# A change to a kernel

A Trainium2 kernel in raw Bass. Each change is traced through the code before it is run; then its result is given, and at the end why.

## The inputs

From the reference program:

~~~python
D_MODEL = 1024
BATCH = 1
SEQ = 256
DEPTH = 1
HEAD_DIM = 64
DIL_GROUPS = ((128, 1), (512, 4), (2048, 16))
DIL_HEADS_PER_GROUP = 4
DIL_HEADS = DIL_HEADS_PER_GROUP * len(DIL_GROUPS)
DIL_OUT = DIL_HEADS_PER_GROUP * HEAD_DIM
SB_HEADS = 8
SB_OUT = SB_HEADS * HEAD_DIM
ROPE_THETA = 500000.0
ROPE_DIMS = HEAD_DIM // 4
Q_BLOCK = 128
N_EXPERTS = 32
TOP_K = 4
D_EXPERT = D_MODEL
SWIGLU_ALPHA = 1.702
SWIGLU_LIMIT = 7.0
MOE_BLOCK = 256
NORM_EPS = 1e-6
NEG_INF = -1e30
IN_COLS = 3 * DIL_HEADS * HEAD_DIM + 3 * SB_HEADS * HEAD_DIM + 2 * D_MODEL
kernel_name = "hybrid_dilated_stickbreaking_moe_layer"
_drawn_inputs = setup_inputs
def setup_inputs(seed: int = 0) -> dict:
    key = jax.random.key(seed)
    ks = jax.random.split(key, 24)
    def normal(k, shape, scale):
        return jax.random.normal(k, shape, jnp.float32) * scale
    L, D, E, F = DEPTH, D_MODEL, N_EXPERTS, D_EXPERT
    positions = (jnp.arange(SEQ, dtype=jnp.int32)[None, :]
                 + jax.random.randint(ks[2], (BATCH, 1), 0, 4096, dtype=jnp.int32))
    return {
        "x": normal(ks[0], (BATCH, SEQ, D), 1.0),
        "c": normal(ks[1], (BATCH, D), 1.0),
        "positions": positions,
        "ada_w": normal(ks[3], (L, D, 6 * D), D ** -0.5),
        "ada_b": normal(ks[4], (L, 6 * D), 0.01),
        "norm_mix_pre": 1.0 + normal(ks[5], (L, D), 0.05),
        "norm_mix_post": 1.0 + normal(ks[6], (L, D), 0.05),
        "norm_ffn_pre": 1.0 + normal(ks[7], (L, D), 0.05),
        "norm_ffn_post": 1.0 + normal(ks[8], (L, D), 0.05),
        "w_in": normal(ks[9], (L, D, IN_COLS), D ** -0.5),
        "w_branch_a": normal(ks[10], (L, DIL_OUT, D), DIL_OUT ** -0.5),
        "w_branch_b": normal(ks[11], (L, SB_OUT, D), SB_OUT ** -0.5),
        "w_out": normal(ks[12], (L, D, D), D ** -0.5),
        "w_router": normal(ks[13], (L, D, E), D ** -0.5),
        "b_router": normal(ks[14], (L, E), 0.01),
        "w_up": normal(ks[15], (L, E, D, 2 * F), D ** -0.5),
        "b_up": normal(ks[16], (L, E, 2 * F), 0.01),
        "w_down": normal(ks[17], (L, E, F, D), F ** -0.5),
        "b_down": normal(ks[18], (L, E, D), 0.01),
    }
def setup_inputs(seed=0):
    import zlib
    import numpy as np
    out = dict(_drawn_inputs(seed))
    spreads = {}
    factors = {'b_up': 8.0, 'b_down': 8.0}
    for name, (base, spread) in spreads.items():
        noise = np.random.default_rng([zlib.crc32(name.encode()), seed]).standard_normal(out[name].shape)
        drawn = base * np.exp(spread * noise) if base else spread * noise
        out[name] = __import__('jax').numpy.asarray(drawn.astype(out[name].dtype))
    for name, factor in factors.items():
        out[name] = (out[name] * factor).astype(out[name].dtype)
    return out
~~~

## The kernel

This version passes the check below. Parts that the changes do not touch are left out, as marked.

~~~python
from contextlib import ExitStack
import numpy as np
import concourse.bass as bass
from concourse import mybir
ALU = mybir.AluOpType
ACT = mybir.ActivationFunctionType
F32 = mybir.dt.float32
I32 = mybir.dt.int32
AX_X = mybir.AxisListType.X
ds = bass.ds
P = 128
D = 1024
KT = D // P
T = 256
TT = T // P
# ... lines 16 to 26 left out
E = 32
# ... lines 28 to 30 left out
LIMIT, ALPHA = 7.0, 1.702
# ... lines 32 to 34 left out
CW = 512
DQ = D // 4
# ... lines 37 to 62 left out
C_ID = 0
C_EPS = C_ID + P
# ... lines 65 to 67 left out
C_ONE, C_LE, C_GE, C_ST, C_NG, C_IOTA = (C_FIRST + i * P for i in range(6))
# ... lines 69 to 74 left out
C_W = C_NUM + 1
# ... lines 76 to 89 left out
    for tt in range(TT):
# ... lines 91 to 117 left out
    def add(self, name, bank):
        self.place[name] = (bank, self.count[bank])
        self.count[bank] += 1
    def bank(self, name):
        return self.place[name][0]
    def wait_free(self, eng, name):
        b, n = self.place[name]
        if not isinstance(n, int) or n > 0:
            eng.wait_ge(self.free[b], n)
    def wait_full(self, eng, name):
        b, n = self.place[name]
        eng.wait_ge(self.full[b], n + 1)
    def wait_read(self, eng, name):
        b, n = self.place[name]
        eng.wait_ge(self.free[b], n + 1)
def layer_kernel(nc, a, out):
    ctx = ExitStack()
    with ctx:
        def sb(name, width, dt=F32, rows=P):
            return ctx.enter_context(nc.sbuf_tensor(name, [rows, width], dt))
        def sem(name):
            return ctx.enter_context(nc.semaphore(name))
        ring = sb("ring", RING * KT * CW)
        cst = sb("cst", C_W)
        x_res = sb("x_res", TT * D)
        hT = sb("hT", KT * T)
        area = sb("area", TT * D + 14848)
# ... lines 145 to 151 stand in the diff
        cols = sb("cols", R_N)
        mod = sb("mod", 48)
        small = sb("small", 96)
# ... lines 155 to 161 stand in the diff
        small_rows = arena[0:R_N, 14592:14592 + P]
        ident = cst[:, C_ID:C_ID + P]
        ones = cst[:, C_ONE:C_ONE + P]
        tri_le = cst[:, C_LE:C_LE + P]
        tri_ge = cst[:, C_GE:C_GE + P]
        iota = cst[:, C_IOTA:C_IOTA + T]
# ... lines 168 to 170 left out
        def chunk(g, width=CW, kt=KT):
            return slot(g)[:, 0:kt * width].rearrange("p (k n) -> p k n", k=kt)
        x3 = x_res[:, :].rearrange("p (t d) -> p t d", t=TT)
        kept = xn[:, :].rearrange("p (b n) -> p b n", n=CW)
        xn3 = xn[:, :].rearrange("p (t d) -> p t d", t=TT)
        hT3 = hT[:, :].rearrange("p (k t) -> p k t", k=KT)
        def region(at, shape):
            n = int(np.prod(shape))
            v = arena[:, at:at + n]
            if len(shape) == 2:
                v = v.rearrange("p (x y) -> p x y", x=shape[0])
            elif len(shape) == 3:
                v = v.rearrange("p (x y z) -> p x y z", x=shape[0], y=shape[1])
            return v
# ... lines 185 to 192 left out
        merged = region(5632, (KT, T))
# ... lines 194 to 199 left out
        S = region(10240, (TT, T))
        Sg = region(10752, (2, TT * P))
        GT = region(11264, (2, T))
        xw = region(11776, (8, T))
        pick = yaT[:, :].rearrange("p (c m) -> p c m", c=4)
        lg = region(13824, (8, TT * E))
        posm = region(14336, (TT, E + 1))
        gate = region(14336 + 2 * (E + 1), (TT, E + 1))
        top = region(14336 + 4 * (E + 1), (TT, 8))
# ... lines 209 to 214 stand in the diff
        gain1 = region(2048, (D,))
        gain2 = region(3072, (D,))
        def junk(tt):
            return arena[:, 8192 + tt * D:8192 + (tt + 1) * D]
        psum = ctx.enter_context(nc.psum_tensor("psum", [P, 8 * 512], F32))
        ps = [psum[:, b * 512:(b + 1) * 512] for b in range(8)]
        acc4 = psum[:, 0:4 * 512].rearrange("p (c t n) -> p c t n", c=4, t=TT)
        bank_full = [sem(f"bank_full{b}") for b in range(8)]
        bank_free = [sem(f"bank_free{b}") for b in range(8)]
        slot_full = [sem(f"slot_full{s}") for s in range(RING)]
        ld_cst, ld_rows, ld_x, ld_pos, ld_small = map(sem, (
            "ld_cst", "ld_rows", "ld_x", "ld_pos", "ld_small"))
        xn_ready, ec_ready, silu_ready, ang_ready, rope_ready = map(sem, (
            "xn_ready", "ec_ready", "silu_ready", "ang_ready", "rope_ready"))
        rot_done, pick_ready, sb_na, sb_e, sb_ln = map(sem, (
            "rot_done", "pick_ready", "sb_na", "sb_e", "sb_ln"))
        sb_sp, sb_l, sb_w, dl_max, dl_exp = map(sem, (
            "sb_sp", "sb_l", "sb_w", "dl_max", "dl_exp"))
        dl_p, sig_ready, merged_ready, x1_ready = map(sem, (
            "dl_p", "sig_ready", "merged_ready", "x1_ready"))
        x1n_ready, sel_ready, lexp_ready, lmax_ready, gate_ready = map(sem, (
# ... lines 236 to 242 stand in the diff
            "rms_ready", "sq_ready"))
        up_full, dn_full, dn_read, ht_full, ht_read, gt_full, gt_read, xg_full, xg_read = map(sem, (
            "up_full", "dn_full", "dn_read", "ht_full", "ht_read", "gt_full", "gt_read",
            "xg_full", "xg_read"))
        ada_sum, sum_zero, ld_bias = map(sem, ("ada_sum", "sum_zero", "ld_bias"))
        ld_gain = [sem("ld_gain1"), sem("ld_gain2")]
        up_tile = [sem(f"up_tile{i}") for i in range(KT)]
        dn_tile = [sem(f"dn_tile{i}") for i in range(FT // 2)]
        up_used, dn_used = sem("up_used"), sem("dn_used")
        xe_full, xe_read = sem("xe_full"), sem("xe_read")
        spilled, restored = sem("spilled"), sem("restored")
        chain = sem("chain")
# ... lines 255 to 285 left out
        un = Units(bank_full, bank_free)
# ... lines 287 to 313 left out
        un.add("grow1a", 6)
        un.add("grow1b", 7)
        un.add("ada_b", 1)
# ... lines 317 to 332 stand in the diff
        released = {}
        for name, unit in [(f"ada{m}", f"ar{m}") for m in range(4)] + [("sbq", "sbq1"), ("sbk", "sbk1"),
                           ("sbv", "sbv1"), ("qk0", "qk01"), ("qk1", "qk11"), ("qk2", "qk21"), ("va0", "va01"),
                           ("va1", "va1"), ("gate0", "g1"), ("gate1", "g3"), ("gate2", "g5"), ("gate3", "g7"),
                           ("wa", "br7"), ("wb", "br7"), ("wo0", "y10"), ("wo1", "y11")]:
# ... lines 338 to 348 left out
        def class_at(eng, e):
            return eng.value_load(order_i[0:1, ds(E + 1 + e, 1)], min_val=0, max_val=NC - 1)
        def by_class(eng, cls, body, tag, root):
            only = [eng.engine]
            nc.br_cmp(cls, 0, f"{tag}_near", f"{tag}_rare1", "IS_EQ", engines=only)
            for k in range(1, NC):
                nc.switch_bb(f"{tag}_rare{k}", parent=root)
                if k < NC - 1:
                    nc.br_cmp(cls, k, f"{tag}_far{k}", f"{tag}_rare{k + 1}", "IS_EQ", engines=only)
                else:
                    nc.br(f"{tag}_far{k}", engines=only)
            with nc.body(f"{tag}_near", parent=root, valid_engines=only):
                body(0)
                nc.br(f"{tag}_done", engines=only)
            nc.switch_bb(f"{tag}_done", parent=root)
            def others():
                for k in range(1, NC):
                    with nc.body(f"{tag}_far{k}", parent=root, valid_engines=only):
                        body(k)
                        nc.br(f"{tag}_done", engines=only)
                    yield k
            return others()
# ... lines 371 to 387 left out
        def _(sp):
            rows = small_rows
            for r, name, count in ((R_C, "c", KT), (R_ADAB, "ada_b", 48), (R_G, "norm_mix_pre", KT),
                                   (R_G + KT, "norm_mix_post", KT), (R_G + 2 * KT, "norm_ffn_pre", KT),
                                   (R_G + 3 * KT, "norm_ffn_post", KT)):
                sp.dma_start(rows[r:r + count, :], a[name][0].rearrange("(k p) -> k p", p=P)).then_inc(ld_rows, 16)
            sp.dma_start(cst[:, 0:C_FIRST], a["cst"][:, 0:C_FIRST]).then_inc(ld_cst, 16)
            sp.dma_start(x3, a["x"][0].rearrange("(t p) d -> p t d", p=P)).then_inc(ld_x, 16)
            for g, (src, kt, width) in enumerate(front):
                if g >= RING:
                    sp.wait_ge(*released[names[g - RING]])
                sp.dma_start(chunk(g, width, kt), src).then_inc(slot_full[g % RING], 16)
# ... lines 400 to 414 left out
            sp.wait_ge(order_ready, 1)
# ... lines 416 to 429 left out
            for tt in range(TT):
                sp.wait_ge(out_ready, 2 * (tt + 1))
                sp.dma_start(out[0, tt * P:(tt + 1) * P, :], xn3[:, tt, :]).then_inc(stored, 16)
            sp.wait_ge(stored, 16 * TT)
        @block.tensor
        def _(pe):
            def arrived(name):
                g = where[name]
                pe.wait_ge(slot_full[g % RING], 16 * (g // RING + 1))
                return g
            def fill(name, steps):
# ... lines 441 to 443 left out
                ins.then_inc(bank_full[un.bank(name)], 1)
            def turn(name, pairs):
                un.wait_free(pe, name)
                for o, i_, idn in pairs:
                    ins = pe.transpose(o, i_, idn)
                ins.then_inc(bank_full[un.bank(name)], 1)
            def bank(name):
                return ps[un.bank(name)]
# ... lines 452 to 461 left out
            def ada_part(unit, ms, rows_sb):
                def rows(m):
# ... lines 464 to 481 left out
                columns(len(ms) - 1, ms[-1]).then_inc(bank_full[un.bank(unit)], 1)
# ... lines 483 to 492 left out
            for n in ("sbq", "sbk"):
                g = arrived(n)
                for m in range(2):
                    steps = chan_unit(f"{n}{m}", chunk(g), 2 * m)
                    if n == "sbq" and m == 0:
                        un.wait_free(pe, "sbq0")
                        for k in range(KT - 1):
                            if k % 2 == 0:
                                un.wait_read(pe, f"hT{k // 2}")
                            pe.matmul(steps[k][0], steps[k][1], steps[k][2], start=k == 0, stop=False,
                                      skip_group_check=True)
# ... lines 504 to 527 left out
            def sb_out(h):
# ... lines 529 to 537 left out
                if h % 2:
                    ins.then_inc(bank_full[un.bank(name)], 1)
# ... lines 540 to 569 left out
            for i in range(SLOTS):
# ... lines 571 to 600 left out
                if i % 2:
                    ins.then_inc(bank_full[un.bank(name)], 1)
            def spread(unit, rows_, half):
                fill(unit, [(bank(unit)[:, :], ones, rows_[:, half * CW:(half + 1) * CW], True, True)])
            pe.wait_ge(ada_sum, 2)
            spread("grow1a", grow, 0)
            spread("grow1b", grow, 1)
            pe.wait_ge(ada_sum, 6)
# ... lines 609 to 614 left out
            ins.then_inc(bank_full[1], 1)
# ... lines 616 to 624 left out
                              ybT[:, k * T:(k + 1) * T], k == 0, k == 3) for k in range(4)])
            def y_unit(tt, dh):
                w = chunk(arrived(f"wo{dh}"))
# ... lines 628 to 662 stand in the diff
                            (ps[3][:, tt * E:(tt + 1) * E], cst[0:1, C_ONE:C_ONE + P], b_router_sb[0:1, :],
                             False, True)]])
            turn_back(1)
            pe.wait_ge(sel_ready, 1)
            sel = lg[:, 2, :]
            fill("rank", [(ps[1][:, 0:E], tri_le, sel[:, 0:E], True, True),
                          (ps[1][:, E:2 * E], ones, sel[:, 0:E], True, False),
# ... lines 670 to 691 stand in the diff
                    for tt in range(TT):
                        ins = pe.matmul(ps[EXTRA_BANKS[k][i]][:, kk * n:(kk + 1) * n],
                                        h2[:, tt, (per * i + kk) * P:(per * i + kk + 1) * P],
                                        S[:, tt, P:P + n], start=(tt == 0), stop=(tt == 1), skip_group_check=True)
                ins.then_inc(xe_full, 1)
            def gathers(banks, i):
                for kk in range(4 * i, 4 * i + 4):
                    for tt in range(TT):
                        ins = pe.matmul(ps[banks[i]][:, kk % 4 * P:(kk % 4 + 1) * P],
# ... lines 701 to 714 stand in the diff
                two = SPILLED[k] > 0
                acts = MAX_U * e + MAX_U - n_u
                turns = MAX_T * e + MAX_T - n_t
                for count, missing in ((up_full, MAX_U - n_u), (ht_full, MAX_T - n_t), (dn_full, MAX_D - n_d),
                                       (xe_full, MAX_X - len(EXTRA_BANKS[k]))):
                    if missing:
                        pe.sem_inc(count, missing)
# ... lines 722 to 783 left out
                pe.wait_ge(s_ready, e + 2)
# ... lines 785 to 805 left out
                for kk in range(FT):
                    if kk % 2 == 0:
                        pe.wait_ge(dn_tile[kk // 2], 16 * e + 16)
                    for p, (G, _) in enumerate(passes):
                        M, W = P // G, D // G
                        q, of = down_tiles(k, p)[kk]
# ... lines 812 to 825 left out
                for p, (G, _) in enumerate(passes):
                    for q in range(4 // G):
                        for tt in range(TT):
                            for g in range(G):
                                r = slice(g * P // G, (g + 1) * P // G)
                                ins = pe.matmul(acc4[:, g * 4 // G + q, tt, :], GT[r, p, tt * P:(tt + 1) * P],
# ... lines 832 to 837 stand in the diff
            for tt in range(TT):
                act.dma_start(pos_i[:, tt:tt + 1], a["positions"][0, tt * P:(tt + 1) * P].rearrange(
                    "(p o) -> p o", o=1)).then_inc(ld_pos, 16)
            act.wait_ge(ld_x, 16)
            n_sq = [0]
            def root_mean_square(src, tt, dst, junk):
                n_sq[0] += 1
                act.activation(junk, src, ACT.Square, accum_out=small[:, dst + tt:dst + tt + 1]).then_inc(sq_ready, 1)
                act.wait_ge(sq_ready, n_sq[0])
                act.activation(small[:, dst + tt:dst + tt + 1], small[:, dst + tt:dst + tt + 1], ACT.Sqrt,
                               scale=1.0 / D, bias=cst[:, C_EPS:C_EPS + 1]).then_inc(rms_ready, 1)
# ... lines 849 to 851 left out
            un.wait_read(act, "rows")
            act.activation(small[:, 8:16], cols[:, R_C:R_C + KT], ACT.Exp, scale=-1.0).then_inc(ec_ready, 1)
            act.wait_ge(ang_ready, 1)
            act.activation(rope[:, 4 * 16:6 * 16], rope[:, 2 * 16:4 * 16], ACT.Sin).then_inc(rope_ready, 1)
            def copy_out(name, dst, src=None):
                un.wait_full(act, name)
                b = ps[un.bank(name)]
                ins = act.activation(dst, b[:, :] if src is None else src, ACT.Copy)
                ins.then_inc(bank_free[un.bank(name)], 1)
            def two(ap):
                return ap.rearrange("p a b -> p (a b)")
            def ada_rows(ms, to):
                for m in ms:
                    copy_out(f"ar{m}", to[:, m % 2 * CW:(m % 2 + 1) * CW])
            ada_rows(range(4), grow)
            act.dma_start(cst[:, C_FIRST:], a["cst"][:, C_FIRST:]).then_inc(ld_cst, 16)
            act.dma_start(bup[:, :], a["b_up"][0].rearrange("e (c n) -> (e c) n", c=4)).then_inc(ld_small, 16)
# ... lines 869 to 875 stand in the diff
                copy_out(f"sbq{m}", two(sbT[:, 2 * m:2 * m + 2, :]))
            for m in range(2):
                copy_out(f"sbk{m}", two(sbT[:, 4 + 2 * m:6 + 2 * m, :]))
            for tt in range(TT):
                copy_out(f"sbv{tt}", vtok[:, tt, DIL_W:DIL_W + SB_W])
            def sb_exp(h):
# ... lines 882 to 884 left out
                act.activation(sbw[:, h % 2, :], sbw[:, 2 + h % 2, :], ACT.Ln, bias=1.0).then_inc(sb_ln, 1)
# ... lines 886 to 892 left out
            for h in range(SB_H + 2):
                if h < len(dil):
                    n, tt, c = dil[h]
                    dst = qk[:, tt, c * CW:(c + 1) * CW] if c < 3 else vtok[:, tt, 0:CW]
# ... lines 897 to 907 left out
            act.dma_start(gain1, a["norm_mix_post"][0:1, :].broadcast_to([P, D])).then_inc(ld_gain[0], 16)
            def gate_copy(n):
                copy_out(f"g{n}", two(gates[:, 2 * n:2 * n + 2, :]))
            for i in range(SLOTS):
                act.wait_ge(dl_max, i + 1)
                act.activation(prob[:, 0:NG * P], prob[:, 0:NG * P], ACT.Exp, bias=small[:, 26:27], scale=SCALE,
                               accum_out=small[:, 28:29]).then_inc(dl_exp, 1)
                act.activation(prob[:, NG * P:], prob[:, NG * P:], ACT.Exp, bias=small[:, 27:28], scale=SCALE,
                               accum_out=small[:, 29:30]).then_inc(dl_exp, 1)
# ... lines 917 to 920 left out
                if i % 2:
                    p = i // 2
                    copy_out(f"dlo{p}", yaT[:, p * T:(p + 1) * T], ps[un.bank(f"dlo{p}")][:, 0:T])
            act.dma_start(gain2, a["norm_ffn_post"][0:1, :].broadcast_to([P, D])).then_inc(ld_gain[1], 16)
            un.wait_read(act, "g7")
            for q in range(4):
                act.activation(two(gates[:, 4 * q:4 * q + 4, :]), two(gates[:, 4 * q:4 * q + 4, :]),
# ... lines 928 to 940 stand in the diff
                               bias=small[:, 50 + tt:51 + tt]).then_inc(lexp_ready, 1)
# ... lines 942 to 948 stand in the diff
                                      ps[EXTRA_BANKS[k][i]][:, 0:per * n].rearrange("p (k t) -> p k t", k=per),
                                      ACT.Copy)
            def tokens_out(banks, i):
                act.activation(XT[:, 4 * i:4 * i + 4, 0:P], ps[banks[i]][:, :].rearrange("p (k t) -> p k t", k=4),
                               ACT.Copy).then_inc(xg_read, 1)
# ... lines 954 to 960 stand in the diff
                act.wait_ge(gt_full, e + 1)
                act.sem_inc(sg_ready, MAX_U - n_u) if n_u < MAX_U else None
                if len(EXTRA_BANKS[k]) < MAX_X:
                    act.sem_inc(xe_read, MAX_X - len(EXTRA_BANKS[k]))
                if not SPILLED[k]:
                    act.sem_inc(spilled, 1)
                act.activation(GT[:, 0:len(passes), :],
                               ps[7][:, 0:len(passes) * T].rearrange("p (c t) -> p c t", t=T), ACT.Copy).then_inc(gt_read, 1)
# ... lines 969 to 971 left out
                if SPILLED[k]:
                    act.wait_ge(acc_done, e + 1)
                    for j in range(SPILLED[k]):
                        ins = act.activation(kept[:, j, :], ps[3 - j], ACT.Copy)
                    ins.then_inc(spilled, 1)
                for u, (_, _, w, _, _) in enumerate(units):
                    act.wait_ge(g_ready, MAX_U * e + MAX_U - n_u + u + 1)
                    act.activation(xw[:, 4 + u % 2, 0:w // 2], xw[:, u % 2, 0:w // 2], ACT.Sigmoid,
                                   scale=ALPHA).then_inc(sg_ready, 1)
# ... lines 981 to 986 stand in the diff
            for tt in range(TT):
                root_mean_square(acc4[:, :, tt, :], tt, 46, junk(tt).rearrange("p (c n) -> p c n", c=4))
        @block.vector
        def _(v):
            n_chain = [0]
            def link(ins):
                n_chain[0] += 1
                ins.then_inc(chain, 1)
                v.wait_ge(chain, n_chain[0])
            def rstd(dst, n):
                v.wait_ge(rms_ready, 2 * n)
                link(v.reciprocal(dst, dst))
            un.wait_full(v, "rows")
            ins = v.tensor_copy(cols[:, :], ps[7][:, 0:R_N])
            ins.then_inc(bank_free[7], 1)
            un.wait_read(v, "rows")
# ... lines 1003 to 1006 left out
            v.sem_inc(xn_ready, 1)
# ... lines 1008 to 1035 left out
            v.sem_inc(ang_ready, 1)
            def mod_part(unit, m0, m1):
                un.wait_full(v, unit)
                ins = v.tensor_tensor(mod[:, m0:m1], ps[un.bank(unit)][:, 0:m1 - m0], cols[:, m0:m1], ALU.add)
                ins.then_inc(bank_free[un.bank(unit)], 1)
# ... lines 1041 to 1047 left out
            for q in range(4):
# ... lines 1049 to 1053 left out
                ins.then_inc(bank_free[q], 1)
            def blocks(ap):
                return ap[:, 0:P], ap[:, T:TRI]
            def sum_step(m, k, first):
# ... lines 1058 to 1066 left out
                if k == KT - 1:
                    v.sem_inc(ada_sum, 1)
            v.memset(grow[:, :], 0.0).then_inc(sum_zero, 1)
            def sb_first(h):
# ... lines 1071 to 1075 left out
                v.tensor_scalar(zs, z, SCALE, None, ALU.mult).then_inc(bank_free[un.bank(f"z{h}")], 1)
# ... lines 1077 to 1080 left out
            def sb_second(h):
# ... lines 1082 to 1087 left out
                v.sem_inc(sb_sp, 1)
            def sb_third(h):
# ... lines 1090 to 1092 left out
                ins.then_inc(bank_free[un.bank(f"c{h}")], 1)
# ... lines 1094 to 1097 left out
                v.sem_inc(sb_l, 1)
# ... lines 1099 to 1127 left out
            v.sem_inc(rot_done, 1)
            for i in range(SLOTS):
# ... lines 1130 to 1134 left out
                ins = v.tensor_tensor_reduce(out=prob[:, 0:TRI], in0=ps[2][:, 0:TRI], in1=cst[:, c:c + TRI],
                                             scale=1.0, scalar=-3e38, op0=ALU.add, op1=ALU.max,
                                             accum_out=small[:, 24:25])
                ins.then_inc(bank_free[2], 1)
# ... lines 1139 to 1142 left out
                ins.then_inc(bank_free[3], 1)
                un.wait_read(v, f"s{i}1")
                un.wait_full(v, f"s{i}2")
                ins = v.tensor_tensor_reduce(out=prob[:, TRI + 2 * T:TRI + 3 * T], in0=ps[4][:, 0:T],
                                             in1=cst[:, c + TRI + 2 * T:c + TRI + 3 * T], scale=1.0,
                                             scalar=small[:, 30:31], op0=ALU.add, op1=ALU.max,
                                             accum_out=small[:, 25:26])
                ins.then_inc(bank_free[4], 1)
# ... lines 1151 to 1153 left out
                v.sem_inc(dl_max, 1)
# ... lines 1155 to 1158 left out
                v.sem_inc(dl_p, 1)
# ... lines 1160 to 1164 left out
            for m in range(KT):
# ... lines 1166 to 1169 left out
                ins.then_inc(bank_free[un.bank(f"br{m}")], 1)
# ... lines 1171 to 1173 left out
            v.sem_inc(merged_ready, 1)
            un.wait_full(v, "dlo1")
            v.memset(row2, 0.0).then_inc(sum_zero, 1)
            def gate_rows(n, gain):
                v.wait_ge(ld_gain[n - 1], 16)
                for dh, unit in enumerate((f"grow{n}a", f"grow{n}b")):
                    un.wait_full(v, unit)
                    ins = v.tensor_tensor(grow[:, dh * CW:(dh + 1) * CW], ps[un.bank(unit)],
                                          gain[:, dh * CW:(dh + 1) * CW], ALU.mult)
                    ins.then_inc(bank_free[un.bank(unit)], 1)
                un.wait_read(v, f"grow{n}a")
                un.wait_read(v, f"grow{n}b")
            mod_part("ada_b", 24, 40)
            scale_cols(72, 32, 2)
            gate_rows(1, gain1)
            v.wait_ge(ld_bias, 32)
# ... lines 1190 to 1219 stand in the diff
            ins.then_inc(bank_free[3], 1)
            un.wait_read(v, "logit")
            for tt in range(TT):
                ins = v.max(top[:, tt, :], logit[:, tt * E:(tt + 1) * E])
            link(ins)
            link(v.tensor_scalar(small[:, 50:52], top[:, :, 0:1].rearrange("p a b -> p (a b)"), -1.0, None, ALU.mult))
            v.sem_inc(lmax_ready, 1)
# ... lines 1227 to 1232 left out
            v.sem_inc(sel_ready, 1)
# ... lines 1234 to 1244 left out
            v.sem_inc(gate_ready, 1)
            un.wait_full(v, "rank")
            for tt in range(TT):
                ins = v.tensor_tensor(lg[:, 4, tt * E:(tt + 1) * E], ps[1][:, tt * E:(tt + 1) * E],
                                      sel[:, tt * E:(tt + 1) * E], ALU.mult)
            ins = v.tensor_copy(lg[:, 5, 0:E], ps[1][:, 2 * E:3 * E])
# ... lines 1251 to 1268 stand in the diff
                        ins = v.tensor_scalar(Sg[:, p, tt * P:(tt + 1) * P], slots,
                                              {0: posm, 64: posm64, P: posm2}[t0][:, tt, ds(e, 1)],
# ... lines 1271 to 1280 stand in the diff
            link(v.scalar_tensor_tensor(out=key, in0=iota[:, 0:E], scalar=-1.0 / E, in1=count, op0=ALU.mult, op1=ALU.add))
            link(v.memset(key[:, 0:1], 2.0 * T))
            link(v.tensor_tensor(own, key[0:E, :], number_id, ALU.mult))
            link(v.tensor_reduce(key_col, own, AX_X, ALU.add))
            link(v.tensor_scalar(own, key[0:E, :], key_col, None, ALU.is_ge))
            link(v.tensor_reduce(rank, own, AX_X, ALU.add))
# ... lines 1287 to 1298 stand in the diff
                base = MAX_U * e + MAX_U - n_u
                for count, missing in ((g_ready, MAX_U - n_u), (m_ready, MAX_U - n_u), (act_ready, MAX_U - n_u),
                                       (ht_read, MAX_T - n_t), (dn_read, MAX_D - n_d),
                                       (restored, 0 if SPILLED[k] else 1)):
                    if missing:
                        v.sem_inc(count, missing)
# ... lines 1305 to 1313 left out
                def finish(u):
# ... lines 1315 to 1317 left out
                    v.tensor_tensor(xw[:, 6 + u % 2, 0:h], xw[:, u % 2, 0:h], xw[:, 4 + u % 2, 0:h],
                                    ALU.mult).then_inc(m_ready, 1)
                    v.wait_ge(m_ready, base + u + 1)
                    v.scalar_tensor_tensor(out=hid[:, p, to:to + h], in0=xw[:, 2 + u % 2, 0:h], scalar=1.0,
                                           in1=xw[:, 6 + u % 2, 0:h], op0=ALU.add, op1=ALU.mult).then_inc(act_ready, 1)
# ... lines 1323 to 1349 left out
            def expert(e, root):
                number, cls = expert_at(v, e), class_at(v, e)
                v.wait_ge(xg_full, 2 * e + 1)
                v.tensor_copy(pick, ident[:, ds(number * 4, 4)].rearrange("p (c m) -> p c m", m=1).broadcast_to(
                    [P, 4, P])).then_inc(pick_ready, 1)
# ... lines 1355 to 1362 stand in the diff
            for tt in range(TT):
                for dh in range(2):
                    w = xn3[:, tt, dh * 512:(dh + 1) * 512]
                    link(v.scalar_tensor_tensor(out=w.rearrange("p (c n) -> p c n", c=2),
                                                in0=acc4[:, 2 * dh:2 * dh + 2, tt, :], scalar=small[:, 46 + tt:47 + tt],
                                                in1=grow[:, dh * 512:(dh + 1) * 512].rearrange("p (c n) -> p c n", c=2),
                                                op0=ALU.mult, op1=ALU.mult))
                    v.tensor_tensor(w, w, x3[:, tt, dh * 512:(dh + 1) * 512], ALU.add).then_inc(out_ready, 1)
# ... lines 1371 to 1384 left out
~~~

## The check

Each version is built for the chip and then run in the instruction-level simulator with its race detector on. The run must end, and the outputs must be finite and agree with the reference within bounds. A version can fail by a data race, a semaphore race, a deadlock, NaN or inf, wrong values, a read of memory that it has not written, or a refusal by the build. The simulator fills memory that was never written with NaN and refuses most reads of bytes that still belong to an earlier tile. The race detector takes semaphore waits and drains, with what follows from them, as order. Queue order serves between TensorE's matmuls and transposes, except in the row-tile case below; on another engine it does not order a compute instruction's write after an earlier compute instruction's read, whatever the distance. It also counts as data races, when nothing orders them, two engines on one PSUM bank and 32-partition quadrant, reads included; two matmuls from different row tiles of one tiling mode into one bank and quadrant; and two Pool instructions in which different Q7 cores both read or both write the same 16 partitions, the cores being counted from each operand's start partition. A wait on an engine's compute instruction covers its earlier compute instructions. Most reads of SBUF or PSUM bytes last written under another tensor's name are refused, padding included.

## Change 1, to the kernel above

~~~diff
--- before.py
+++ after.py
@@ -145,7 +145,7 @@
         yaT = sb("yaT", 2 * T)
         ybT = sb("ybT", 4 * T)
         grow = sb("grow", D)
-        b_down_sb = sb("b_down_sb", D, rows=E)
+        b_down_sb = sb("b_down_sb", DQ)
         bup = sb("bup", CW)
         silu_rep = sb("silu_rep", KT * 32)
         w_router_sb = sb("w_router_sb", KT * E)
@@ -155,7 +155,6 @@
         rope = sb("rope", 6 * TT * HALF)
         pos_i = sb("pos_i", TT, I32)
         b_router_sb = sb("b_router_sb", E, rows=1)
-        cls_i = sb("cls_i", 1, I32)
         order_i = sb("order_i", 2 * (E + 1), I32)
         xn = area[:, 0:TT * D]
         arena = area[:, TT * D:]
@@ -209,6 +208,7 @@
         posm2 = region(14336 + 4 * (E + 1) + 16, (TT, E + 1))
         posm64 = region(0, (TT, E + 1))
         gT = region(14592, (T,))
+        gate4 = region(11776, (TT, P))
         lpT = region(10240, (T,))
         ada_sums = [grow[:, 0:CW], grow[:, CW:D]] + [region(i * CW, (CW,)) for i in (0, 1, 2, 3, 8, 9)]
         row2 = region(4096, (D,))
@@ -236,7 +236,8 @@
             "x1n_ready", "sel_ready", "lexp_ready", "lmax_ready", "gate_ready"))
         cls_ready, s_ready, g_ready, sg_ready = map(sem, (
             "cls_ready", "s_ready", "g_ready", "sg_ready"))
-        place_ready, order_ready = sem("place_ready"), sem("order_ready")
+        place_ready, order_ready, first_slots = sem("place_ready"), sem("order_ready"), sem("first_slots")
+        gates_wide = sem("gates_wide")
         m_ready, act_ready, acc_done, out_ready, stored = map(sem, (
             "m_ready", "act_ready", "acc_done", "out_ready", "stored"))
         rms_ready, sq_ready = map(sem, (
@@ -317,16 +318,18 @@
         for dh in range(2):
             for tt in range(TT):
                 un.add(f"y{tt}{dh}", 2 * tt + dh)
-        for q in range(4):
-            un.add(f"h2T{q}", 4 + q)
-        un.add("lpart", 2)
+        for tt in range(TT):
+            for q in range(4):
+                un.add(f"h2T{tt}{q}", 4 + q)
+        un.add("lpart0", 0)
+        un.add("grow2a", 2)
+        un.add("grow2b", 3)
+        un.add("lpart1", 1)
         un.add("logit", 3)
         for n, b in (("hb00", 4), ("hb01", 5), ("hb10", 6), ("hb11", 7)):
             un.add(n, b)
         un.add("gateT", 2)
         un.add("rank", 1)
-        un.add("grow2a", 4)
-        un.add("grow2b", 5)
         for b in range(4):
             un.add(f"acc{b}", b)
         un.add("order", 6)
@@ -628,35 +631,49 @@
                 n = f"y{tt}{dh}"
                 fill(n, [(bank(n)[:, :], merged[:, k, tt * P:(tt + 1) * P], w[:, k, :], k == 0, k == KT - 1)
                          for k in range(KT)])
-            pe.wait_ge(merged_ready, 1)
-            for tt in range(TT):
-                for dh in range(2):
-                    y_unit(tt, dh)
-            for tt in range(TT):
+            def turn_norm(tt):
                 pe.wait_ge(x1n_ready, tt + 1)
                 for q in range(4):
-                    if tt == 0:
-                        un.wait_free(pe, f"h2T{q}")
-                    for i in range(2):
-                        ins = pe.transpose(ps[4 + q][:, i * T + tt * P:i * T + (tt + 1) * P],
-                                           xn3[:, tt, (2 * q + i) * P:(2 * q + i + 1) * P], ident)
-                    if tt == TT - 1:
-                        ins.then_inc(bank_full[4 + q], 1)
-            pe.wait_ge(ld_small, 64)
-            un.wait_free(pe, "lpart")
+                    turn(f"h2T{tt}{q}", [(ps[4 + q][:, i * P:(i + 1) * P],
+                                          xn3[:, tt, (2 * q + i) * P:(2 * q + i + 1) * P], ident) for i in range(2)])
+            def logit_parts(tt):
+                name = f"lpart{tt}"
+                un.wait_free(pe, name)
+                for k in range(KT):
+                    if k % 2 == 0:
+                        un.wait_read(pe, f"h2T{tt}{k // 2}")
+                    ins = pe.matmul(bank(name)[E * (k % 4):E * (k % 4 + 1), 0:P], w_router_sb[:, k * E:(k + 1) * E],
+                                    hT3[:, k, tt * P:(tt + 1) * P], start=k < 4, stop=k >= 4, skip_group_check=True)
+                ins.then_inc(bank_full[un.bank(name)], 1)
+            pe.wait_ge(merged_ready, 1)
+            for tt in range(TT):
+                for dh in range(2):
+                    if tt == 0 or dh == 0:
+                        y_unit(tt, dh)
+            w = chunk(arrived("wo1"))
+            un.wait_free(pe, "y11")
             for k in range(KT):
-                if k % 2 == 0:
-                    un.wait_read(pe, f"h2T{k // 2}")
-                ins = pe.matmul(ps[2][E * (k % 4):E * (k % 4 + 1), 0:T], w_router_sb[:, k * E:(k + 1) * E], hT3[:, k, :],
-                                start=k < 4, stop=k >= 4, skip_group_check=True)
-            ins.then_inc(bank_full[2], 1)
+                if k == KT // 2:
+                    turn_norm(0)
+                ins = pe.matmul(bank("y11")[:, :], merged[:, k, P:T], w[:, k, :], start=k == 0, stop=k == KT - 1,
+                                skip_group_check=True)
+            ins.then_inc(bank_full[un.bank("y11")], 1)
+            pe.wait_ge(ld_small, 112)
+            logit_parts(0)
+            pe.wait_ge(ada_sum, 8)
+            pe.wait_ge(rms_ready, 5)
+            spread("grow2a", row2, 0)
+            spread("grow2b", row2, 1)
+            turn_norm(1)
+            logit_parts(1)
             def turn_back(tt):
                 for hf in range(2):
                     n = f"hb{tt}{hf}"
                     turn(n, [(bank(n)[:, k * P:(k + 1) * P], hT3[:, 4 * hf + k, tt * P:(tt + 1) * P], ident)
                              for k in range(4)])
             turn_back(0)
-            un.wait_read(pe, "lpart")
+            un.wait_read(pe, "lpart0")
+            un.wait_read(pe, "lpart1")
             fill("logit", [s for tt in range(TT) for s in
                            [(ps[3][:, tt * E:(tt + 1) * E], lpT[:, tt * P:(tt + 1) * P], cst[:, C_STACK:C_STACK + E],
                              True, False),
@@ -670,22 +687,10 @@
                           (ps[1][:, E:2 * E], tri_le, sel[:, E:2 * E], False, True),
                           (ps[1][:, 2 * E:3 * E], ones, sel[:, 0:E], True, False),
                           (ps[1][:, 2 * E:3 * E], ones, sel[:, E:2 * E], False, True)])
-            pe.wait_ge(ada_sum, 8)
-            spread("grow2a", row2, 0)
-            spread("grow2b", row2, 1)
-            pe.wait_ge(gate_ready, 1)
-            turn("gateT", [(ps[2][0:E, tt * P:(tt + 1) * P], gate[:, tt, 0:E], ident) for tt in range(TT)])
-            un.wait_read(pe, "gateT")
-            for b in range(4):
-                un.wait_free(pe, f"acc{b}")
-                for tt in range(TT):
-                    ins = pe.matmul(acc4[:, b, tt, :], gT[0:E, tt * P:(tt + 1) * P], b_down_sb[:, b * DQ:(b + 1) * DQ],
-                                    start=tt == 0, stop=True, skip_group_check=True)
-            ins.then_inc(acc_done, 1)
+            pe.wait_ge(gates_wide, 1)
+            turn("gateT", [(ps[2][:, tt * P:(tt + 1) * P], gate4[:, tt, :], ident) for tt in range(TT)])
             for n in ("hb00", "hb01", "hb10", "hb11"):
                 un.wait_read(pe, n)
-            un.wait_read(pe, "grow2a")
-            un.wait_read(pe, "grow2b")
             def extras(k, i):
                 n, per = P // PASSES[k][1][0], KT // len(EXTRA_BANKS[k])
                 for kk in range(per):
@@ -701,14 +706,24 @@
                                         h2[:, tt, kk * P:(kk + 1) * P], S[:, tt, 0:P],
                                         start=(tt == 0 and kk % 4 == 0), stop=(tt == 1), skip_group_check=True)
                 ins.then_inc(xg_full, 1)
-            pe.wait_ge(s_ready, 1)
+            pe.wait_ge(first_slots, 1)
             gathers(FIRST_BANKS, 0)
             gathers(FIRST_BANKS, 1)
+            un.wait_read(pe, "gateT")
+            for b in range(4):
+                un.wait_free(pe, f"acc{b}")
+            for tt in range(TT):
+                for b in range(4):
+                    r = slice(b * E, (b + 1) * E)
+                    ins = pe.matmul(acc4[:, b, tt, :], gT[r, tt * P:(tt + 1) * P], b_down_sb[r, :],
+                                    start=tt == 0, stop=True, skip_group_check=True)
+            ins.then_inc(acc_done, 1)
             pe.wait_ge(place_ready, 1)
             place = lg[0:E, 3, 0:E]
             fill("order", [(ps[6][0:1, 0:E], cst[0:E, C_NUM:C_NUM + 1], place, True, True),
                            (ps[6][0:1, E:2 * E], lg[0:E, 1, 2:3], place, True, True)])
-            pe.wait_ge(order_ready, 1)
+            pe.wait_ge(cls_ready, 1)
+            pe.wait_ge(s_ready, 1)
             def body(e, k):
                 passes, units = PASSES[k], up_units(k)
                 n_u, n_t, n_d = len(units), len(TURN_BANKS[k]), sum(map(len, DOWN_BANKS[k]))
@@ -832,6 +847,7 @@
                                                 Y[r, p, q * DQ:(q + 1) * DQ], start=False, stop=True,
                                                 skip_group_check=True)
                 ins.then_inc(acc_done, 1)
+                pe.wait_ge(order_ready, 1)
             experts(pe, "pe", lambda e, root: [by_class(pe, class_at(pe, e), lambda k: body(e, k), "pe", root)])
         @block.scalar
         def _(act):
@@ -869,7 +885,8 @@
             act.dma_start(w_router_sb[:, :].rearrange("p (k n) -> p k n", k=KT),
                           a["w_router"][0].rearrange("(k p) n -> p k n", p=P)).then_inc(ld_small, 16)
             act.dma_start(b_router_sb[:, :], a["b_router"]).then_inc(ld_small, 16)
-            act.dma_start(b_down_sb[:, :], a["b_down"][0]).then_inc(ld_small, 16)
+            for c in range(4):
+                act.dma_start(b_down_sb[c * E:(c + 1) * E, :], a["b_down"][0][:, c * DQ:(c + 1) * DQ]).then_inc(ld_small, 16)
             act.wait_ge(sum_zero, 1)
             act.dma_start(grow[0:1, :], a["ada_b"][0:1, 4 * CW:6 * CW]).then_inc(ld_bias, 16)
             for m in range(2):
@@ -928,13 +945,33 @@
                                ACT.Sigmoid).then_inc(sig_ready, 1)
             act.wait_ge(sum_zero, 2)
             act.dma_start(row2[0:1, :], a["ada_b"][0:1, 10 * CW:12 * CW]).then_inc(ld_bias, 16)
-            for tt in range(TT):
+            def halves_mean_square(of, ready, tt, dst):
                 for dh in range(2):
-                    un.wait_full(act, f"y{tt}{dh}")
-                root_mean_square(psum[:, 2 * tt * 512:(2 * tt + 2) * 512], tt, 38, junk(tt))
-                act.wait_ge(x1_ready, 2 * tt + 2)
-                root_mean_square(x3[:, tt, :], tt, 42, junk(tt))
-            copy_out("lpart", lpT, ps[2][:, 0:T])
+                    ready(dh)
+                    n_sq[0] += 1
+                    act.activation(junk(tt)[:, dh * CW:(dh + 1) * CW], of(dh), ACT.Square,
+                                   accum_out=small[:, 56 + dh:57 + dh]).then_inc(sq_ready, 1)
+                    act.wait_ge(sq_ready, n_sq[0])
+                    if dh == 0:
+                        n_sq[0] += 1
+                        act.activation(small[:, 58:59], small[:, 56:57], ACT.Identity, scale=1.0 / D,
+                                       bias=cst[:, C_EPS:C_EPS + 1]).then_inc(sq_ready, 1)
+                        act.wait_ge(sq_ready, n_sq[0])
+                act.activation(small[:, dst + tt:dst + tt + 1], small[:, 57:58], ACT.Sqrt,
+                               scale=1.0 / D, bias=small[:, 58:59]).then_inc(rms_ready, 1)
+            for tt in range(TT):
+                halves_mean_square(lambda dh: ps[2 * tt + dh], lambda dh: un.wait_full(act, f"y{tt}{dh}"), tt, 38)
+                halves_mean_square(lambda dh: x3[:, tt, dh * CW:(dh + 1) * CW],
+                                   lambda dh: act.wait_ge(x1_ready, 2 * tt + dh + 1), tt, 42)
+            copy_out("lpart0", lpT[:, 0:P], ps[un.bank("lpart0")][:, 0:P])
+            for q in (2, 3):
+                un.wait_full(act, f"h2T1{q}")
+                for i in range(2):
+                    k = 2 * q + i
+                    ins = act.activation(hT3[:, k, P:T], ps[4 + q][:, i * P:(i + 1) * P], ACT.Identity,
+                                         scale=small[:, 72 + k:73 + k], bias=mod[:, 24 + k:25 + k])
+                ins.then_inc(bank_free[4 + q], 1)
+            copy_out("lpart1", lpT[:, P:T], ps[un.bank("lpart1")][:, 0:P])
             act.wait_ge(lmax_ready, 1)
             for tt in range(TT):
                 act.activation(lg[:, 1, tt * E:(tt + 1) * E], lg[:, 0, tt * E:(tt + 1) * E], ACT.Exp,
@@ -942,7 +979,12 @@
             for tt in range(TT):
                 for hf in range(2):
                     copy_out(f"hb{tt}{hf}", h2[:, tt, hf * 512:(hf + 1) * 512])
-            copy_out("gateT", gT[0:E, :], ps[un.bank("gateT")][0:E, 0:T])
+            act.wait_ge(gate_ready, 1)
+            for tt in range(TT):
+                ins = act.activation(gate4[:, tt, :].rearrange("p (c e) -> p c e", c=4),
+                                     gate[:, tt, 0:E].rearrange("p (c e) -> p c e", c=1).broadcast_to([P, 4, E]), ACT.Copy)
+            ins.then_inc(gates_wide, 1)
+            copy_out("gateT", gT, ps[un.bank("gateT")][:, 0:T])
             def extra_out(k, i):
                 n, per = P // PASSES[k][1][0], KT // len(EXTRA_BANKS[k])
                 return act.activation(XT[:, per * i:per * (i + 1), P:P + n],
@@ -954,7 +996,7 @@
             for i in range(2):
                 act.wait_ge(xg_full, i + 1)
                 tokens_out(FIRST_BANKS, i)
-            act.wait_ge(order_ready, 1)
+            act.wait_ge(cls_ready, 1)
             def body(e, k):
                 passes, units = PASSES[k], up_units(k)
                 n_u = len(units)
@@ -981,6 +1023,7 @@
                 for i in range(2):
                     act.wait_ge(xg_full, 2 * e + i + 3)
                     tokens_out(GATHER_BANKS[k], i)
+                act.wait_ge(order_ready, 1)
             experts(act, "act",
                     lambda e, root: [by_class(act, class_at(act, e), lambda k: body(e, k), "act", root)])
             act.wait_ge(acc_done, E + 1)
@@ -1190,30 +1233,39 @@
             for m in (10, 11):
                 for k in range(KT):
                     sum_step(m, k, False)
-            for tt in range(TT):
+            def norm_turned(tt, qs):
+                for q in qs:
+                    un.wait_full(v, f"h2T{tt}{q}")
+                    for i in range(2):
+                        k = 2 * q + i
+                        ins = v.tensor_scalar(hT3[:, k, tt * P:(tt + 1) * P], ps[4 + q][:, i * P:(i + 1) * P],
+                                              small[:, 72 + k:73 + k], mod[:, 24 + k:25 + k], ALU.mult, ALU.add)
+                    ins.then_inc(bank_free[4 + q], 1)
+            for tt in range(TT):
+                for dh in range(2):
+                    n_ = f"y{tt}{dh}"
+                    if tt == 1 and dh == 1:
+                        norm_turned(0, range(4))
+                    un.wait_full(v, n_)
+                    v.wait_ge(sq_ready, TT + 6 * tt + 2 * dh + 1)
+                    v.tensor_tensor(xn3[:, tt, dh * CW:(dh + 1) * CW], ps[un.bank(n_)][:, :],
+                                    grow[:, dh * CW:(dh + 1) * CW], ALU.mult).then_inc(bank_free[un.bank(n_)], 1)
                 v.wait_ge(rms_ready, 3 + 2 * tt)
                 link(v.reciprocal(small[:, 38 + tt:39 + tt], small[:, 38 + tt:39 + tt]))
+                un.wait_read(v, f"y{tt}0")
+                un.wait_read(v, f"y{tt}1")
                 for dh in range(2):
-                    n_ = f"y{tt}{dh}"
-                    w = xn3[:, tt, dh * 512:(dh + 1) * 512]
-                    ins = v.scalar_tensor_tensor(out=w, in0=ps[un.bank(n_)][:, :], scalar=small[:, 38 + tt:39 + tt],
-                                                 in1=grow[:, dh * 512:(dh + 1) * 512], op0=ALU.mult, op1=ALU.mult)
-                    ins.then_inc(bank_free[un.bank(n_)], 1)
-                    un.wait_read(v, n_)
-                    r = x3[:, tt, dh * 512:(dh + 1) * 512]
-                    link(v.tensor_tensor(r, r, w, ALU.add))
-                    v.sem_inc(x1_ready, 1)
+                    r = x3[:, tt, dh * CW:(dh + 1) * CW]
+                    v.scalar_tensor_tensor(out=r, in0=xn3[:, tt, dh * CW:(dh + 1) * CW], scalar=small[:, 38 + tt:39 + tt],
+                                           in1=r, op0=ALU.mult, op1=ALU.add).then_inc(x1_ready, 1)
+                if tt == 1:
+                    gate_rows(2, gain2)
                 v.wait_ge(rms_ready, 4 + 2 * tt)
+                v.wait_ge(x1_ready, 2 * tt + 2)
                 link(v.reciprocal(small[:, 42 + tt:43 + tt], small[:, 42 + tt:43 + tt]))
                 v.tensor_scalar(xn3[:, tt, :], x3[:, tt, :], small[:, 42 + tt:43 + tt], None,
                                 ALU.mult).then_inc(x1n_ready, 1)
-            for q in range(4):
-                un.wait_full(v, f"h2T{q}")
-                for i in range(2):
-                    k = 2 * q + i
-                    ins = v.tensor_scalar(hT3[:, k, :], ps[4 + q][:, i * T:(i + 1) * T], small[:, 72 + k:73 + k],
-                                          mod[:, 24 + k:25 + k], ALU.mult, ALU.add)
-                ins.then_inc(bank_free[4 + q], 1)
+            norm_turned(1, range(2))
             un.wait_full(v, "logit")
             logit, expl, sel, rest = lg[:, 0, :], lg[:, 1, :], lg[:, 2, :], lg[:, 3, :]
             ins = v.tensor_copy(logit, ps[3][:, 0:TT * E])
@@ -1251,18 +1303,23 @@
             ins.then_inc(bank_free[1], 1)
             un.wait_read(v, "rank")
             for tt in range(TT):
-                v.tensor_scalar(posm[:, tt, 0:E], lg[:, 4, tt * E:(tt + 1) * E], -1.0, None, ALU.add)
+                ins = v.tensor_scalar(posm[:, tt, 0:E], lg[:, 4, tt * E:(tt + 1) * E], -1.0, None, ALU.add)
+            link(ins)
+            def slots_of(e):
+                for tt in range(TT):
+                    ins = v.tensor_scalar(S[:, tt, :], iota, posm[:, tt, ds(e, 1)], None, ALU.is_equal)
+                return ins
+            slots_of(0).then_inc(first_slots, 1)
+            link(v.memset(order_i[:, :], 0))
+            for tt in range(TT):
                 v.tensor_scalar(posm64[:, tt, 0:E], lg[:, 4, tt * E:(tt + 1) * E], -1.0 - P // 2, None, ALU.add)
                 v.tensor_scalar(posm2[:, tt, 0:E], lg[:, 4, tt * E:(tt + 1) * E], -1.0 - P, None, ALU.add)
             link(v.memset(lg[:, 6, 0:E + 1], 0.0))
             for least in CLASS_FROM:
                 link(v.scalar_tensor_tensor(out=lg[:, 6, 0:E], in0=lg[:, 5, 0:E], scalar=least - 0.5,
                                             in1=lg[:, 6, 0:E], op0=ALU.is_ge, op1=ALU.add))
-            v.tensor_copy(cls_i[:, :], lg[:, 6, 0:1]).then_inc(cls_ready, 1)
-            gate_rows(2, gain2)
-            def one_hot(e, k):
-                for tt in range(TT):
-                    v.tensor_scalar(S[:, tt, :], iota, posm[:, tt, ds(e, 1)], None, ALU.is_equal)
+            v.tensor_copy(order_i[0:1, E + 1:E + 2], lg[0:1, 6, 0:1]).then_inc(cls_ready, 1)
+            def gates_of(e, k):
                 for p, (G, t0) in enumerate(PASSES[k]):
                     slots = cst[:, {1: C_IOTA, 2: C_I64, 4: C_I32}[G]:][:, 0:P]
                     for tt in range(TT):
@@ -1271,10 +1328,10 @@
                                               gate[:, tt, ds(e, 1)], ALU.is_equal, ALU.mult)
                 ins.then_inc(s_ready, 1)
             v.wait_ge(cls_ready, 1)
-            first = v.value_load(cls_i[0:1, 0:1])
+            first = class_at(v, 0)
             for k in range(NC):
                 with v.If(first == k):
-                    one_hot(0, k)
+                    gates_of(0, k)
             count, key, own = lg[:, 5, 0:E], lg[:, 7, 0:E], lg[0:E, 0, 0:E]
             number_id = ident[0:E, 0:E]
             key_col, rank, class_col = (lg[0:E, 1, i:i + 1] for i in range(3))
@@ -1287,12 +1344,10 @@
             link(v.tensor_tensor(own, lg[0:E, 6, 0:E], number_id, ALU.mult))
             v.tensor_scalar(lg[0:E, 3, 0:E], cst[0:E, C_RANK:C_RANK + E], rank, None, ALU.is_equal)
             v.tensor_reduce(class_col, own, AX_X, ALU.add).then_inc(place_ready, 1)
-            link(v.memset(order_i[:, :], 0))
             un.wait_full(v, "order")
-            v.tensor_copy(order_i[0:1, 0:E], ps[6][0:1, 0:E])
-            v.tensor_copy(order_i[0:1, E + 1:2 * E + 1], ps[6][0:1, E:2 * E]).then_inc(order_ready, 1)
-            v.wait_ge(order_ready, 1)
-            v.wait_ge(ld_small, 64)
+            v.tensor_copy(order_i[0:1, 1:E], ps[6][0:1, 1:E])
+            v.tensor_copy(order_i[0:1, E + 2:2 * E + 1], ps[6][0:1, E + 1:2 * E]).then_inc(order_ready, 1)
+            v.wait_ge(ld_small, 112)
             def body(e, k):
                 passes, units = PASSES[k], up_units(k)
                 n_u, n_t, n_d = len(units), len(TURN_BANKS[k]), sum(map(len, DOWN_BANKS[k]))
@@ -1355,8 +1410,10 @@
                 v.wait_ge(xg_full, 2 * e + 2)
                 v.wait_ge(gt_full, e + 1)
                 v.wait_ge(xe_full, MAX_X * e + MAX_X)
+                v.wait_ge(order_ready, 1)
                 following, its_class = expert_at(v, e + 1), class_at(v, e + 1)
-                return [by_class(v, its_class, lambda k: one_hot(following, k), "hot", root),
+                slots_of(following)
+                return [by_class(v, its_class, lambda k: gates_of(following, k), "hot", root),
                         by_class(v, cls, lambda k: body(e, k), "dve", root)]
             experts(v, "dve", expert)
             rstd(small[:, 46:48], 4)
~~~

### Trace

1. Hunks in order.
 - `b_down_sb` becomes [128, 256]. `cls_i` goes. `gate4 = region(11776, (TT, P))` is new, as are semaphores `first_slots` and `gates_wide`.
 - Units: `h2T{tt}{q}` on banks 4-7, `lpart0` on 0, `grow2a/b` on 2/3, `lpart1` on 1.
 - PE: `y11` is split around `turn_norm(0)`. Logit parts run per token tile, `grow2` is spread earlier, gathers precede the bias product, and the bias product uses 32-row tiles. `order_ready` is replaced by `cls_ready`/`s_ready` at the start and waited on at the end of each body.
 - ACT: `b_down` arrives in four DMAs. Mean squares run in halves through `small[56:59]`. ACT normalises `h2T12/13` and widens the gates.
 - DVE: `xn3` holds the unscaled product, `gate_rows(2)` moves up, `slots_of`/`gates_of` are split, and `order_i` is filled in two parts.

2. Unit order per bank against PE issue order.
 - Bank 0: y00, lpart0, acc0. Bank 1: y01, lpart1, rank, acc1. Bank 2: y10, grow2a, gateT, acc2. Bank 3: y11, grow2b, logit, acc3.
 - Banks 4-7: h2T0q, h2T1q, hb; then `order` on 6.
 - PE issues in that order, so the counts agree. `bank_free[6]` is raised by DVE for h2T02 and ACT for h2T12. ACT waits for h2T12 full, which PE raises only after waiting for h2T02 free, so the increments are ordered.

3. `sq_ready`. Two initial norms give 2.
 - Tile 0, y: Square 3, Identity 4, Square 5. Tile 0, x: 6, 7, 8. Tile 1, y: 9, 10, 11. Tile 1, x: 12, 13, 14.
 - DVE waits `TT + 6*tt + 2*dh + 1` = 3, 5, 9, 11, exactly the Squares that read the bank DVE reads next. ACT and DVE therefore never share a y bank unordered.
 - `rms_ready` goes 3, 4, 5, 6, then 8 at the end, matching `3+2*tt`, `4+2*tt` and `rstd(..., 4)`.

4. Does ACT overwrite `small[57]` or `small[58]` while the earlier Sqrt reads them? The next Square writes 56 and is waited on. That wait covers the earlier Sqrt, and only then are 58 and 57 written. The value is sqrt(s1/D + (s0/D + eps)), as before.

5. DVE hazards in the y loop.
 - `un.wait_read` on both y units precedes the read of `xn3` and, at tt=1, the overwrite of `grow`.
 - `x1_ready` 2*tt+2 is waited on before `xn3` is overwritten and `x3` read. ACT reads an `x3` half only at `x1_ready` 2*tt+dh+1. Ordered.

6. Is there a cycle around the split `y11`?
 - PE stops at k=4 for `x1n_ready` 1, which needs y00, y01 and ACT's tile 0 work only. DVE then takes y10, waits for h2T0q (just transposed), then for y11 (PE resumes).
 - `logit_parts(0)` needs y00 freed and h2T0q read; both are done. The `grow2` spreads need `ada_sum` 8, `rms_ready` 5 and y10/y11 freed, all issued before DVE reaches `gate_rows(2, gain2)`.
 - `x1n_ready` 2 follows, then h2T1q. No cycle. The transposes sit in banks 4-7, so the open group in bank 3 keeps its bits.

7. `hT3` for tile 1: DVE writes k 0-3 and ACT k 4-7, disjoint. ACT's `mod[:, 24+k]` and `small[:, 72+k]` were written by DVE before `x1_ready`. The Trainium skill's ScalarE page allows per-partition pointers for scale and bias. PE waits for each h2T1q read before its matmul.

8. `lpart`: column quadrants 32*(k%4), start at k<4. Each quadrant is cleared once and then accumulated, and all use the full 128 rows, so no row tiles clash. Columns 0:128 of all 128 partitions are written before the copy to `lpT`. `lpT` shares bytes with `S`; DVE writes `S` after `rank` is full, and PE issues `rank` after `logit`, so its read is over.

9. `ld_small`: bup, w_router, b_router and four pieces are 7*16 = 112. Both printed waits use 112, the full total.

10. `gate4` occupies 11776-12032, inside `xw[:, 0, :]` and clear of S, Sg, GT, lg and posm. ACT writes all 128 columns after `gate_ready`. PE reads at `gates_wide`. DVE's first `xw` write needs a PE up result, later in PE order. `gT` ends at 14848, the arena's end, and posm2 ends at 14550.

11. Bias product: `gT[r]` and `b_down_sb[r]` with r = 32b..32b+32 go to bank b. Is one bank written from two row tiles here? Bank b takes only tile b. start at tt=0 clears the bank, and tt=1 writes other columns with clear bits and so overwrites. Row c*32+e holds gate e and b_down block c, so the product is right. The one `acc_done` increment sits on the last matmul; the Trainium skill's TensorE page says matmuls complete in program order.

12. `S`: `slots_of(0)` follows `link(ins)` on posm. For later experts DVE waits `xg_full` 2e+2, `gt_full` e+1 and `xe_full`, so PE has finished with S and Sg. The `s_ready` increment comes after the S writes on the same engine, and a wait on it covers them.

13. `order_i`: the memset is linked, then column E+1 is written with `cls_ready`. At e=0 the engines read column E+1, and DVE also column 0, which is expert 0 as `key[:, 0:1] = 2T` arranges. The late copies write 1:E and E+2:2E+1, disjoint from those. Every later read follows `order_ready`. Columns E and 2E+1 stay 0.

14. Bank 6. DVE's `v.tensor_copy(order_i[0:1, 1:E], ps[6][0:1, 1:E])` was followed by PE's `order_ready` wait before body 0. That wait is now at the body's end. Can PE write bank 6 in body 0 while DVE still reads it?
 - DVE issues the copies before expert 0's `pick_ready`, g_ready and act_ready increments, so any bank 6 write behind one of these is ordered.
 - The up unit banks, `EXTRA_BANKS` and PE's wait on `pick_ready` are in lines left out. This stays open: a race exists only if bank 6 is written before the first such wait.

15. Other cycles at the start: `order` needs `place_ready`, which DVE reaches without PE after `rank`. ACT frees gateT before waiting for `xg_full`. `order_ready` needs only PE's `order`, issued before body 0. Nothing closes a loop.

16. Every printed count, bank sequence and alias closes. The riskiest printed access is DVE's read of bank 6 after PE's early `order_ready` wait was dropped. The DVE increments after that read close it if body 0 consumes one before touching bank 6, and the printed lines do not settle that. With no fault shown, the forecast is a pass, with a bank conflict on bank 6 as the main alternative.

Verdict before the run: it passes the check (chance of passing: 66 in 100).

### Result

The version passed the check. It also gave the right result on a Trainium2 chip.

## Why change 1 passed

A near version failed with a data race:

~~~text
PsumBankConflict: PSUM bank conflict (core 0): DVE READ(psum) and the earlier Activation READ(psum) both use PSUM bank 0, partitions 0-31, and nothing orders them: the earlier instruction is Activation instruction #108 and engine DVE is only synchronized with Activation instructions through #106.
Prior Instruction I-2707 : ACT Activation wait:S[bank_full0]>=21 out=[dt.float32@area_set+10240:[[16896, 128], [1, 512]], dt.float32@small_set+56:[[96, 128], [1, 1]]] in=[dt.float32@psum_set:[[4096, 128], [1, 512]], 0, 1, 0] func=ActivationFunctionType.Square  update:S[sq_ready]++1
[cut]
~~~

From that version to this one:

~~~diff
--- before.py
+++ after.py
@@ -1248,4 +1248,5 @@
                         norm_turned(0, range(4))
                     un.wait_full(v, n_)
+                    v.wait_ge(sq_ready, TT + 6 * tt + 2 * dh + 1)
                     v.tensor_tensor(xn3[:, tt, dh * CW:(dh + 1) * CW], ps[un.bank(n_)][:, :],
                                     grow[:, dh * CW:(dh + 1) * CW], ALU.mult).then_inc(bank_free[un.bank(n_)], 1)
~~~

In the passing kernel before the change, DVE read the y banks only after `v.wait_ge(rms_ready, 3 + 2 * tt)`. The Sqrt behind that count follows ACT's Square of the same banks. The change moves DVE's multiply ahead of the `rms_ready` wait, so ACT's Square and DVE's `tensor_tensor` both become eligible once PE fills the bank. `un.wait_full(v, n_)` orders each only after PE.

The line that restores order is `v.wait_ge(sq_ready, TT + 6 * tt + 2 * dh + 1)`. Two initial Squares give 2. Each `halves_mean_square` call adds 3 (Square, Identity, Square), and there are two calls per tile. The y Squares therefore raise `sq_ready` to 3, 5, 9 and 11, which are the values the formula gives.

The near version differs only by lacking this wait. Its message names the pair's memory: a DVE read and Activation #108, a Square reading bank 0, partitions 0-31, with DVE synchronized only through #106. The message prints no DVE instruction, but the one added line makes it the y00 multiply.

The deciding rule is the check's: two engines on one PSUM bank and quadrant need an order, reads included. The PSUM page supports it: on trn2, ScalarE-read with VectorE-read raised `PSUM_COLLISION` and mostly returned wrong data. The near version on a chip: not run.

The trace in hindsight. The forecast was right. Step 3 decided it: it recounted `sq_ready` and matched 3, 5, 9, 11 to the Squares, the very wait the near version lacks.

Step 14 left open whether body 0 touches bank 6 before waiting on DVE; this rests on left-out lines. The simulator pass shows no such race on the paths that this run executed, without showing which line closes it. Step 16 ranked that place riskiest, though the near version broke at the place closed in step 3. Steps 10 and 13 also lean on left-out lines, for the first `xw` write and for `expert_at`.

To carry over. When a reader of a PSUM bank is moved ahead of a wait on another engine that also reads the bank, check that a new wait covers that engine's read, and recount its value for every trip; waiting for TensorE's fill does not order two readers.
